# A change to a kernel

A Trainium2 kernel in Tile. Each change is traced through the code before it is run; then its result is given, and at the end why.

## The inputs

From the reference program:

~~~python
D_MODEL = 2048
BATCH = 1
SEQ = 256
DEPTH = 1
DEC_BATCH = 8
DEC_SEQ = 16
PAST_LEN = 128
CHUNK = 64
D_POOL = D_MODEL
POOL_WINDOWS = (2, 4, 8, 16)
N_POOL_GROUPS = len(POOL_WINDOWS)
POOL_GROUP = D_POOL // N_POOL_GROUPS
POOL_KEEP = max(POOL_WINDOWS) - 1
D_INNER = 2 * D_MODEL
SSD_HEAD_DIM = 64
SSD_HEADS = D_INNER // SSD_HEAD_DIM
SSD_GROUPS = 8
HEADS_PER_GROUP = SSD_HEADS // SSD_GROUPS
D_STATE = 128
CONV_W = 4
D_CONV = D_INNER + 2 * SSD_GROUPS * D_STATE
SSD_CHUNK = CHUNK
NORM_GROUP = D_INNER // SSD_GROUPS
D_FF = 4 * D_MODEL
N_BRANCH = 2
OFF_POOL = 0
OFF_Z = OFF_POOL + D_POOL
OFF_XBC = OFF_Z + D_INNER
OFF_DT = OFF_XBC + D_CONV
OFF_GATE = OFF_DT + SSD_HEADS
IN_COLS = OFF_GATE + N_BRANCH * D_MODEL
EPS = 1e-6
kernel_name = 'hybrid_pool_ssd_stream_step'
_drawn_inputs = setup_inputs
def setup_inputs(seed: int = 0) -> dict:
    key = jax.random.key(seed)
    ks = jax.random.split(key, 24)
    f32 = jnp.float32
    nrm = lambda k, shape, s: jax.random.normal(k, shape, f32) * s
    dt0 = jnp.exp(jax.random.uniform(ks[9], (DEPTH, SSD_HEADS), f32, math.log(1e-3), math.log(1e-1)))
    return {
        'x_prompt': nrm(ks[0], (BATCH, SEQ, D_MODEL), 1.0),
        'x_sample': nrm(ks[1], (DEC_BATCH, DEC_SEQ, D_MODEL), 1.0),
        'state_pool': nrm(ks[2], (DEPTH, DEC_BATCH, POOL_KEEP, D_POOL), 1.0),
        'state_conv': nrm(ks[3], (DEPTH, DEC_BATCH, CONV_W - 1, D_CONV), 1.0),
        'state_ssm': nrm(ks[4], (DEPTH, DEC_BATCH, SSD_HEADS, SSD_HEAD_DIM, D_STATE), 0.1),
        'w_in': nrm(ks[5], (DEPTH, D_MODEL, IN_COLS), D_MODEL ** -0.5),
        'pool_w': nrm(ks[6], (DEPTH, N_POOL_GROUPS, POOL_GROUP, POOL_GROUP), POOL_GROUP ** -0.5),
        'pool_scale': 1.0 + nrm(ks[7], (DEPTH, D_POOL), 0.1),
        'conv_w': nrm(ks[8], (DEPTH, CONV_W, D_CONV), CONV_W ** -0.5),
        'conv_b': nrm(ks[10], (DEPTH, D_CONV), 0.01),
        'dt_bias': dt0 + jnp.log(-jnp.expm1(-dt0)),
        'a_log': jnp.log(jax.random.uniform(ks[11], (DEPTH, SSD_HEADS), f32, 1.0, 16.0)),
        'd_skip': 1.0 + nrm(ks[12], (DEPTH, SSD_HEADS), 0.1),
        'ssd_norm': 1.0 + nrm(ks[13], (DEPTH, D_INNER), 0.1),
        'w_pool_proj': nrm(ks[14], (DEPTH, D_POOL, D_MODEL), D_POOL ** -0.5),
        'w_ssd_proj': nrm(ks[15], (DEPTH, D_INNER, D_MODEL), D_INNER ** -0.5),
        'w_out': nrm(ks[16], (DEPTH, D_MODEL, D_MODEL), D_MODEL ** -0.5),
        'g_mix_pre': 1.0 + nrm(ks[17], (DEPTH, D_MODEL), 0.1),
        'g_mix_post': 1.0 + nrm(ks[18], (DEPTH, D_MODEL), 0.1),
        'w_up': nrm(ks[19], (DEPTH, D_MODEL, D_FF), D_MODEL ** -0.5),
        'w_down': nrm(ks[20], (DEPTH, D_FF, D_MODEL), D_FF ** -0.5),
        'g_mlp_pre': 1.0 + nrm(ks[21], (DEPTH, D_MODEL), 0.1),
        'g_mlp_post': 1.0 + nrm(ks[22], (DEPTH, D_MODEL), 0.1),
    }
def setup_inputs(seed=0):
    import zlib
    import numpy as np
    out = dict(_drawn_inputs(seed))
    spreads = {}
    factors = {'conv_b': 3.425}
    for name, (base, spread) in spreads.items():
        noise = np.random.default_rng([zlib.crc32(name.encode()), seed]).standard_normal(out[name].shape)
        drawn = base * np.exp(spread * noise) if base else spread * noise
        out[name] = __import__('jax').numpy.asarray(drawn.astype(out[name].dtype))
    for name, factor in factors.items():
        out[name] = (out[name] * factor).astype(out[name].dtype)
    return out
~~~

## The kernel

This version passes the check below. Parts that the changes do not touch are left out, as marked.

~~~python
from contextlib import ExitStack, contextmanager, nullcontext
import concourse.bass as bass
import concourse.tile as tile
from concourse import mybir
F32 = mybir.dt.float32
F32R = mybir.dt.float32r
I32 = mybir.dt.int32
AF = mybir.ActivationFunctionType
ALU = mybir.AluOpType
PSUM = bass.MemoryType.PSUM
DRAM = bass.MemoryType.DRAM
P = 128
T = 384
TP = 256
NB = 8
TS_ = 16
DM = 2048
KD = DM // P
G = 8
NH = 64
EPS = 1e-6
WINDOWS = (2, 4, 8, 16)
MAGIC = 1597463007.0
NWARM = 6
C_IDENT, C_ONES, C_MASK, C_CM, C_BM = 0, 128, 256, 768, 1024
C_RC, C_SCAN, C_END = 1032, 1096, 1504
V_GPRE, V_GMLP, V_PSC, V_CW, V_CB, V_NRM, V_DSK, V_DTB, V_ALOG, V_PAR, V_END = 0, 16, 32, 48, 240, 288, 320, 352, 353, 354, 384
def build(ctx, tc, io):
    nc = tc.nc
    v, s, te, gp, sy = nc.vector, nc.scalar, nc.tensor, nc.gpsimd, nc.sync
    consts = ctx.enter_context(tc.tile_pool(name="consts", bufs=1))
    wpool = ctx.enter_context(tc.tile_pool(name="wpool", bufs=3))
    psm = ctx.enter_context(tc.tile_pool(name="psm", bufs=2, space=PSUM))
    pss = ctx.enter_context(tc.tile_pool(name="pss", bufs=6, space=PSUM))
    dram = ctx.enter_context(tc.tile_pool(name="dram", bufs=1, space=DRAM))
    cst = consts.tile([P, C_END], F32, name="cst")
    onesr = consts.tile([P, P], F32R, name="onesr")
    vec = consts.tile([P, V_END], F32, name="vec")
    ident = cst[:, C_IDENT : C_IDENT + P]
    ones = cst[:, C_ONES : C_ONES + P]
    def mmtile(name):
        return psm.tile([P, 512], F32, tag="mm", name=name)
    def sstile(name):
        return pss.tile([P, 512], F32, tag="ss", name=name)
    def behind(ins):
        return nullcontext() if ins is None else tc.issue_after(ins.ins)
    cut = [None, None]
    def wfetch(src, name):
        w = wpool.tile([P, 1024], F32, tag="w", name=f"w_{name}")
        sy.dma_start(w, src)
        return w, name
    def wsplit(f):
        w, name = f
        h = wpool.tile([P, 1024], F32R, tag="wh", name=f"wh_{name}")
        l = wpool.tile([P, 1024], F32R, tag="wl", name=f"wl_{name}")
        cut[0] = s.activation(h, w, AF.Copy)
        cut[1] = v.tensor_tensor(l, w, h.bitcast(F32), ALU.subtract)
        return h, l
    def dve_later():
        return behind(cut[1])
    @contextmanager
    def later():
        with behind(cut[0]), behind(cut[1]):
            yield
    def wload(src, name):
        return wsplit(wfetch(src, name))
    def woven(a):
        return a.rearrange("p (a n) -> p n a", a=2)
    def pairs(a):
        return a.rearrange("p (n a) -> p n a", a=2)
    def even_odd(a):
        return a.rearrange("p (n a) -> p a n", a=2)
    def halves(a):
        return a.rearrange("p (a n) -> p a n", a=2)
    def mm3w(out, wh, wl, xh, xl, first, last):
        return mm3(pairs(out), wh, wl, woven(xh), woven(xl), first, last)
    def mm3(out, wh, wl, xh, xl, first, last, **how):
        te.matmul(out, wh, xh, start=first, stop=False, **how)
        te.matmul(out, wh, xl, start=False, stop=False, **how)
        return te.matmul(out, wl, xh, start=False, stop=last, **how)
    last = [None]
    bank = [mmtile]
    chain = [False]
    def half(o, q, wl_, rhs):
        h, l = wl_
        with behind(last[0] if chain[0] else None):
            for k in range(8):
                i = q * 8 + k
                c = slice(k * P, k * P + P)
                ins = mm3w(o, h[:, c], l[:, c], rhs[i][0], rhs[i][1], i == 0, i == len(rhs) - 1)
        last[0] = ins
    queue, ready = [], []
    def take(src, name):
        if not queue and not ready:
            return wload(src, name)
        while queue and len(ready) < 3:
            ready.append((queue[0][1], wload(*queue.pop(0))))
        got, hl = ready.pop(0)
        assert got == name, (got, name)
        return hl
    steps = []
    def tick():
        for todo in steps:
            todo.pop(0)()
        steps[:] = [todo for todo in steps if todo]
    def proj(units, rhs, name, hook=None):
        o = bank[0](f"pj_{name}")[:, :T]
        for q, src in enumerate(units):
            half(o, q, take(src, f"{name}_{q}"), rhs)
            if hook:
                hook()
            tick()
        return o
    def moving(o, units, lhs, tail, done, pool=None, own=0, hook=None, mid=None, held=None):
        nk = 2 * len(units)
        n = len(units)
        def mm(b, wh, wl, k, k2):
            t = slice(b * P, b * P + P)
            c = slice(k2 * 512, k2 * 512 + 512)
            mh, ml = lhs[k][0][:, t], lhs[k][1][:, t]
            out, vh, vl = pairs(o[b]), woven(wh[:, c]), woven(wl[:, c])
            te.matmul(out, mh, vh, start=k == 0 and b != held, stop=False, skip_group_check=b == held)
            te.matmul(out, mh, vl, start=False, stop=False, skip_group_check=b == held)
            last[0] = te.matmul(out, ml, vh, start=False, stop=k == nk - 1, skip_group_check=b == held)
# ... lines 125 to 133 left out
        for kp in range(n - own, n):
            f, name = wfetch(*units[kp])
            h = pool.tile([P, 1024], F32R, name=f"eh_{name}")
            l = pool.tile([P, 1024], F32R, name=f"el_{name}")
# ... lines 138 to 148 left out
    def three(name):
        return [sstile(f"{name}_{b}") for b in range(3)]
    def newton(y, a, hm):
        v.tensor_scalar(y.bitcast(I32), hm.bitcast(I32), -0.5, MAGIC - 2.0**22 - 2.0**30, ALU.mult, ALU.add)
        for _ in range(3):
            v.tensor_tensor(a, y, y, ALU.mult)
            v.tensor_tensor(a, a, hm, ALU.mult)
            v.scalar_tensor_tensor(out=y, in0=a, scalar=1.5, in1=y, op0=ALU.add, op1=ALU.mult)
        return y
    def norm_bc(pool, sumsq, n, name, after=None):
        h = pool.tile([P, T], F32R, tag="nr", name=f"nh_{name}", bufs=2)
        l = pool.tile([P, T], F32R, tag="nr", name=f"nl_{name}", bufs=2)
# ... lines 161 to 168 left out
        a = pool.tile([P, T], F32, tag="nr", name=f"na_{name}", bufs=2)
        y = pool.tile([P, T], F32, tag="nr", name=f"ny_{name}", bufs=2)
        return newton(y, a, hm)
    a_scr = [dram.tile([P, T], F32, name=f"a_scr{i}") for i in range(32)]
    ma_scr = [dram.tile([P, T], F32, name=f"ma_scr{i}") for i in range(KD)]
    gb_scr = [dram.tile([P, T], F32, name=f"gb_scr{i}") for i in range(KD)]
    t_scr = [dram.tile([T, P], F32, name=f"t_scr{i}") for i in range(40)]
    d_scr = dram.tile([P, NH], F32, name="d_scr")
    cum_scr = dram.tile([NH, T], F32, name="cum_scr")
    dec_scr = dram.tile([NH, NB], F32, name="dec_scr")
    win = io["w_in"]
    def in_units(i):
        return [win[i - 5, 0], win[i - 5, 1]]
    main = ExitStack()
    small = main.enter_context(tc.tile_pool(name="small", bufs=1, side="right"))
    xgp = main.enter_context(tc.tile_pool(name="xgp", bufs=1, side="right"))
    rstd = small.tile([P, T], F32, name="rstd")
    yx = small.tile([P, 56], F32, name="yx")[:, :3]
    xg, xr = [], []
    pha = ExitStack()
    pa = pha.enter_context(tc.tile_pool(name="pha", bufs=2, reuse_waits="tile"))
    warm = pa.tile([P, 512], mybir.dt.bfloat16, name="warm", bufs=1)
    XW = T + 512
    x0 = pa.tile([P, 928], F32, name="x0g", bufs=1)[:, : KD + XW]
# ... lines 193 to 202 left out
    def xload(k, n):
        x = pa.tile([P, n, XW], F32, name=f"xw{k}", bufs=1)
        for j in range(n):
            for c in (slice(0, cuts[1]), slice(cuts[1], XW)) if k == 1 else (slice(0, XW),):
                sy.dma_start(x[:, j, c], io["xw"][k + j][:, c])
            xr.append(x[:, j, :T])
        eu[k] = x[:, 0, T:] if n == 1 else x[:, :, T:]
    def tload(b):
        x = pa.tile([P, DM], F32, name=f"xt{b}", bufs=1)
        sy.dma_start(x, io["x_tok"][b])
        xs3.append(x)
# ... lines 214 to 225 left out
    def xsplit(k):
        x = xr[k]
        h = xgp.tile([P, T], F32R, name=f"xgh{k}")
        l = xgp.tile([P, T], F32R, name=f"xgl{k}")
        g1 = x0[:, k : k + 1]
        s.activation(h, x, AF.Copy, scale=g1)
        xg.append((h, l))
        return v.scalar_tensor_tensor(
            out=l, in0=x, scalar=g1, in1=h.bitcast(F32), op0=ALU.mult, op1=ALU.subtract
        )
    early = [sstile(f"pj_p{n}")[:, :T] for n in range(4)]
    turn, low = [None], [None]
    def esplit(k):
        w = eu[k]
        n = 1 if k < 4 else 2
        h = wpool.tile([P, 1024], F32R, tag="wh", name=f"wh_e{k}")[:, : n * 512]
        l = wpool.tile([P, 1024], F32R, tag="wl", name=f"wl_e{k}")[:, : n * 512]
# ... lines 243 to 272 left out
    sx, hx, ax = (pa.tile([P, 3], F32, name=f"{n}x", bufs=1) for n in ("s", "h", "a"))
    def square(b, ins):
        with behind(ins):
            s.activation(xs3[b], xs3[b], AF.Square, accum_out=sx[:, b : b + 1])
# ... lines 277 to 293 left out
    dgh = pa.tile([P, 3, P], F32R, name="dgh", bufs=1)
    dgl = pa.tile([P, 3, P], F32R, name="dgl", bufs=1)
# ... lines 296 to 308 left out
    tok = small.tile([P, 11, NH], F32, name="tok")
    decb = small.tile([P, NH, NB], F32, name="decb")
    with tc.tile_pool(name="phc", bufs=1, reuse_waits="tile") as pc, tc.tile_pool(name="phc2", bufs=2, reuse_waits="tile") as pc2:
        pst = pc.tile([P, KD, NB, 15], F32, name="pst")
        gp.dma_start(pst, io["state_pool"])
        bufs = []
        for i in range(2):
            b = pc.tile([P, 640], F32, name=f"pbuf{i}")[:, :519]
            gp.memset(b[:, :15], 0.0)
            bufs.append(b)
        A = [
            (pc.tile([P, T], F32R, name=f"ah{n}"), pc.tile([P, T], F32R, name=f"al{n}")) for n in range(KD)
        ]
        dd = [[None] * 4 for _ in range(4)]
        def pool_tile(gi, k4):
# ... lines 324 to 338 left out
            stg = pc2.tile([P, 9, 15], F32, tag="stg", name=f"pstg{k}")
            s.copy(stg[:, 0, :], bf[:, 256:271])
            s.copy(stg[:, 1:, :], sv[:, :, 16:])
            gp.dma_start(io["new_pool"][k], stg)
            def rest():
                pool_rest(gi, k4, bf)
            return rest
        def pool_rest(gi, k4, bf):
# ... lines 347 to 351 left out
            while sh < w:
                nx = pc2.tile([P, 519], F32, tag="win", name=f"win{k}_{sh}")
                lo = 2 * sh - 1
                v.tensor_tensor(nx[:, lo:], cur[:, lo:], cur[:, lo - sh : 519 - sh], ALU.add)
                cur, sh = nx, sh * 2
            d = pc2.tile([P, T], F32, tag="d", name=f"d{k}")
            v.scalar_tensor_tensor(
                out=d[:, :TP], in0=cur[:, 15:271], scalar=1.0 / w, in1=pv, op0=ALU.mult, op1=ALU.subtract
            )
            v.scalar_tensor_tensor(
                out=d[:, TP:].rearrange("p (b t) -> p b t", b=NB),
                in0=cur[:, 271:].rearrange("p (b t) -> p b t", b=NB)[:, :, 15:],
                scalar=1.0 / w,
# ... lines 365 to 367 left out
            )
            rc = cst[:, C_RC + gi * 16 : C_RC + gi * 16 + 16]
            v.tensor_tensor(d[:, :16], cur[:, 15:31], rc, ALU.mult)
            v.tensor_tensor(d[:, :16], d[:, :16], pv[:, :16], ALU.subtract)
            h = pc.tile([P, T], F32R, tag=f"dh{k4}", name=f"dh{k}", bufs=1)
            l = pc.tile([P, T], F32R, tag=f"dl{k4}", name=f"dl{k}", bufs=1)
# ... lines 374 to 376 left out
        def pool_map(gi, after=None):
            for hf in range(2):
                h, l = wload(io["pool_w"][gi, hf], f"pw{gi}_{hf}")
                for n2 in range(2):
                    n = gi * 4 + hf * 2 + n2
                    o = sstile(f"pw{n}")[:, :T]
                    with behind(after):
                        for k in range(4):
                            c = slice((n2 * 4 + k) * P, (n2 * 4 + k + 1) * P)
                            mm3w(o, h[:, c], l[:, c], dd[gi][k][0], dd[gi][k][1], k == 0, k == 3)
                    ah, al = (halves(a) for a in A[n])
                    sc = vec[:, V_PSC + n : V_PSC + n + 1]
                    s.activation(ah, even_odd(o), AF.Copy, scale=sc)
                    v.scalar_tensor_tensor(
                        out=al, in0=even_odd(o), scalar=sc, in1=ah.bitcast(F32), op0=ALU.mult, op1=ALU.subtract
                    )
        def gate_a(i):
            ps = proj([io["w_ga"][i, q] for q in range(2)], xg, f"ga{i}")
            sg = pc2.tile([P, T], F32, tag="sg", name=f"sg{i}", bufs=5)
            v.tensor_tensor(halves(sg), even_odd(ps), halves(rstd), ALU.mult)
            s.activation(sg, sg, AF.Sigmoid)
            return sg
        def pool_out(i, sg):
            ps = proj([io["w_pp"][i, q] for q in range(2)], A, f"pp{i}")
            v.tensor_tensor(halves(sg), even_odd(ps), halves(sg), ALU.mult)
            gp.dma_start(ma_scr[i], sg)
        def dt_phase(pb):
            ps = mmtile("pj_dt")[:, :T]
            for q in range(2):
                w = wpool.tile([P, 1024], F32, tag="w", name=f"w_dt{q}")
                hl = wpool.tile([P, 8, 2, NH], F32R, tag="wh", name=f"wh_dt{q}")
# ... lines 408 to 415 left out
            n64 = lambda nm: pb.tile([NH, T], F32, name=nm)
            dtb = vec[:NH, V_DTB : V_DTB + 1]
            alog = vec[:NH, V_ALOG : V_ALOG + 1]
            raw, ab, e, t1, t2, q = (n64(x) for x in ("raw", "ab", "e", "t1", "t2", "q"))
            nA = pb.tile([NH, 1], F32, name="nA")
            with behind(s.copy(halves(raw), even_odd(ps[NH:]))):
                s.activation(nA, alog, AF.Exp)
            v.tensor_tensor(halves(raw), even_odd(ps[:NH]), halves(raw), ALU.add)
            v.tensor_tensor(raw, raw, rstd[:NH], ALU.mult)
            s.activation(ab, raw, AF.Abs, bias=dtb)
# ... lines 426 to 438 left out
            v.tensor_scalar(dta, dt, nA, -1.0, ALU.mult, ALU.mult)
            v.tensor_tensor_scan(cum, cst[:NH, C_SCAN : C_SCAN + T], dta, 0.0, ALU.mult, ALU.add)
            sy.dma_start(cum_scr, cum)
            nb = n64("nb")
            tot = pb.tile([NH, 1], F32, name="tot")
            v.tensor_tensor(tot, cum[:, 127:128], cum[:, 255:256], ALU.add)
            v.tensor_scalar(nb[:, :P], cum[:, :P], cum[:, 127:128], None, ALU.subtract)
            v.tensor_scalar(we[:, :P], cum[:, :P], tot, -1.0, ALU.subtract, ALU.mult)
            v.tensor_scalar(we[:, P:TP], cum[:, P:TP], cum[:, 255:256], -1.0, ALU.subtract, ALU.mult)
            cs = cum[:, TP:].rearrange("h (b t) -> h b t", b=NB)
            last = cs[:, :, TS_ - 1 : TS_]
            v.tensor_tensor(
                we[:, TP:].rearrange("h (b t) -> h b t", b=NB), last.to_broadcast([NH, NB, TS_]), cs, ALU.subtract
            )
            s.activation(we, we, AF.Exp)
            v.tensor_tensor(dtw, dt, we, ALU.mult)
            s.activation(nb[:, TP:], cum[:, TP:], AF.Exp)
            dec = pb.tile([NH, NB], F32, name="dec")
            s.activation(dec, last.squeeze(2), AF.Exp)
            sy.dma_start(dec_scr, dec)
            sy.dma_start(decb, dec_scr.partition_broadcast(P))
            srcs = [cum[:, i * P : i * P + P] for i in range(3)] + [dt[:, i * P : i * P + P] for i in range(3)]
            srcs += [dtw[:, i * P : i * P + P] for i in range(3)] + [nb[:, :P], nb[:, TP:]]
            return srcs
        def dt_turn(srcs):
            for r in range(2):
                part = srcs[r * 8 : r * 8 + 8]
                o = sstile(f"tk{r}")
                for i, a in enumerate(part):
                    te.transpose(o[:, i * NH : i * NH + NH], a, ident[:NH, :NH])
                v.tensor_copy(
                    tok[:, r * 8 : r * 8 + len(part), :].rearrange("p a h -> p (a h)"), o[:, : len(part) * NH]
                )
        waiting = []
        for gi in range(4):
            for k4 in range(4):
                rest = pool_tile(gi, k4)
                if gi == 1 and k4 < 2:
                    waiting.append(rest)
                else:
                    rest()
                if gi and k4 == (gi == 1):
                    if gi == 1:
                        bank[0] = sstile
                        sg = []
                        for i in range(4):
                            sg.append(gate_a(i))
                            if waiting:
                                with later():
# ... lines 488 to 492 left out
        for nb in range(4):
# ... lines 494 to 499 left out
    def gate_b(i, pool, tag, hook=None):
        ps = proj([io["w_gb"][i, q] for q in range(2)], xg, f"gb{i}", hook)
        t = pool.tile([P, T], F32, tag=tag, name=f"gbt{i}")
        with later():
            v.tensor_tensor(halves(t), even_odd(ps), halves(rstd), ALU.mult)
            s.activation(t, t, AF.Sigmoid)
        gp.dma_start(gb_scr[i], t)
    with tc.tile_pool(name="phd", bufs=2, reuse_waits="tile") as pd, tc.tile_pool(
        name="phd1", bufs=1, reuse_waits="tile"
    ) as pd1:
        cst_ = pd1.tile([P, 48, 9, 3], F32, name="cstate")
        gp.dma_start(cst_, io["state_conv"])
        cbuf = []
        for i in range(3):
            b = pd1.tile([P, 24, 19], F32, name=f"cbuf{i}")
            gp.memset(b[:, 0, :3], 0.0)
            cbuf.append(b)
        seg = lambda a: a.rearrange("p (b t) -> p b t", b=24)
        ncv = [0]
        def conv_in(ui, c, hook=None):
# ... lines 520 to 522 left out
            with later():
                for a in range(2):
                    c12 = slice(a * 12, a * 12 + 12)
                    v.tensor_tensor(
                        b[:, c12, 3:],
# ... lines 528 to 531 left out
            with later() if 3 < ncv[0] <= 6 else nullcontext():
                s.copy(b[:, 16:, :3], cst_[:, c, 1:])
            s.copy(b[:, 1:16, :3], b[:, 0:15, 16:])
            s.copy(cst_[:, c], b[:, 15:, 16:])
            return b
        silu = [None]
        def taps(b, c, tag, nb):
            a = pd.tile([P, T], F32, tag="cacc", name=f"cacc{c}")
            w = lambda j: vec[:, V_CW + c * 4 + j : V_CW + c * 4 + j + 1]
            s.activation(seg(a), b[:, :, 0:16], AF.Copy, scale=w(0))
            for j in range(1, 4):
                v.scalar_tensor_tensor(
                    out=seg(a), in0=b[:, :, j : j + 16], scalar=w(j), in1=seg(a), op0=ALU.mult, op1=ALU.add
                )
            o = pd.tile([P, T], F32, tag=tag, name=f"xs{c}", bufs=nb)
            silu[0] = s.activation(o, a, AF.Silu, bias=vec[:, V_CB + c : V_CB + c + 1])
            return o
        def conv(ui, c, tag, nb, hook=None):
            return taps(conv_in(ui, c, hook), c, tag, nb)
        def doubled(o, src):
            for q in range(2):
                gp.dma_start(o[q::2], src.rearrange("(l t) n -> t l n", l=2))
        tokd = pd.tile([P, 2, NH], F32, name="tokd", bufs=1)
        gp.dma_start(d_scr, tok[:, 8])
        doubled(tokd, d_scr)
        def turned(src, i, o, od):
            xb, scr = [], t_scr[i]
            def turn():
                xb.append(pd.tile([P, T], F32, tag="xb", name=f"xb{i}"))
                v.transpose(xb[0], src)
            def spread():
                for q in range(4):
                    p32 = slice(q * 32, q * 32 + 32)
                    gp.dma_start(
                        scr[:, p32].rearrange("(j a) b -> a j b", a=32),
                        xb[0][p32].rearrange("p (j b) -> p j b", b=32),
                    )
            wait = [lambda: None] if i < 32 else []
            nb = o.shape[1]
            def fetch():
                gp.dma_start(o, scr[: nb * P].rearrange("(b t) n -> t b n", b=nb))
                doubled(od, scr[TP:])
            steps.append(wait + [turn, spread, fetch])
        def xturned(D, g, j):
            S = D.p[j // 2]
            if j % 2 == 0:
                S.xT = pd.tile([P, 2, 3, P], F32, tag="xT", name=f"xT{S.nm}", bufs=1)
                S.xD = pd.tile([P, 2, 2, P], F32, tag="xD", name=f"xD{S.nm}", bufs=1)
            turned(D.xs[j], g * 4 + j, S.xT[:, j % 2], S.xD[:, :, j % 2])
        def lump(fn):
            with behind(last[0]):
                last[0] = fn()
        class Pair:
            pass
        def pload(S):
            S.hs = pd.tile([P, NB, 2 * P], F32, tag="hs", name=f"hs{S.nm}")
            gp.dma_start(S.hs, io["ssm"][S.qd])
        def cload(S):
            S.cbcs = []
            for q in range(2):
                cbc = pd.tile([P, 2, T], F32, tag="cbc", name=f"cbc{S.nm}_{q}")
                s.dma_start(cbc, cum_scr[S.h0 + q * 2 : S.h0 + q * 2 + 2, :].partition_broadcast(P))
                S.cbcs.append(cbc)
        def t_cb(D):
            D.cb = sstile(f"cb{D.g}")
            for sb, t0, c0, n in ((0, 0, 0, 256), (1, P, 256, P), (2, TP, T, P)):
                i = te.matmul(
                    D.cb[:, c0 : c0 + n], D.BT[:, sb * P : sb * P + P], D.CT[:, t0 : t0 + n], start=True, stop=True
                )
            return i
        def t_yi(S):
            S.yi = S.py[:, 256:]
            for c in range(4):
                for r in range(2):
                    i = te.matmul(
                        S.yi[c * 32 : c * 32 + 32, :],
                        S.D.Cm[:, r, c * 32 : c * 32 + 32],
                        S.hs[:, 2 * c + r, :],
                        start=r == 0,
                        stop=r == 1,
                    )
            return i
        def t_yT(S):
            S.Ys = []
            for q in range(2):
                Y = sstile(f"Y{S.nm}_{q}")
                i = te.transpose(Y[:, TP:T], S.yis[:, q], ident)
                S.Ys.append(Y)
            return i
        def t_Y(S):
            for q, Y in enumerate(S.Ys):
                for sb, e0, c0, n in ((0, 0, 0, TP), (1, TP, P, P), (2, T, TP, P)):
                    for c in range(4):
                        i = te.matmul(
                            Y[c * 32 : c * 32 + 32, c0 : c0 + n],
                            S.xdt[:, q, sb, c * 32 : c * 32 + 32],
                            S.E[:, q * 2 + c // 2, e0 : e0 + n],
                            start=False,
                            stop=sb > 0,
                            skip_group_check=True,
                        )
            return i
        def t_pp(S, py):
            S.pp = py[:, :256]
            for b in range(2):
                for bl, xl in ((0, 0), (0, 1), (1, 0)):
                    i = te.matmul(
                        pairs(S.pp),
                        S.D.Bhl[:, bl, b, :],
                        S.xhl[:, xl, :, b, :].rearrange("p j n -> p n j"),
                        start=b + bl + xl == 0,
                        stop=b + bl == 2,
                        skip_group_check=True,
                    )
            return i
        def bside(D):
            D.Bhl = pd.tile([P, 2, 2, P], F32R, tag="Bhl", name=f"Bhl{D.g}", bufs=1)
            D.Bd = pd.tile([P, 2, 2, P], F32R, tag="Bd", name=f"Bd{D.g}", bufs=1)
            sign = vec[:, V_PAR + 1 : V_PAR + 2]
            with dve_later():
                s.activation(D.Bhl[:, 0], D.Bt, AF.Copy)
                v.tensor_tensor(D.Bhl[:, 1], D.Bt, D.Bhl[:, 0].bitcast(F32), ALU.subtract)
                s.activation(D.Bd[:, 0], D.BD, AF.Copy, scale=sign)
                v.scalar_tensor_tensor(
                    out=D.Bd[:, 1], in0=D.BD, scalar=sign, in1=D.Bd[:, 0].bitcast(F32), op0=ALU.mult, op1=ALU.subtract
                )
        def cside(D):
            D.Cm = pd.tile([P, 2, P], F32, tag="Cm", name=f"Cm{D.g}", bufs=1)
            v.tensor_tensor(
                D.Cm,
                D.CT[:, TP:].unsqueeze(1).to_broadcast([P, 2, P]),
                cst[:, C_CM : C_CM + 256].rearrange("p (a t) -> p a t", a=2),
                ALU.mult,
            )
        def mside(D):
            D.cbm = pd.tile([P, 512], F32, tag="cbm", name=f"cbm{D.g}", bufs=1)
            v.tensor_tensor(D.cbm, D.cb, cst[:, C_MASK : C_MASK + 512], ALU.mult)
        def yside(S):
            S.yis = pd.tile([P, 2, P], F32, tag="yis", name=f"yis{S.nm}", bufs=1)
            S.ready = v.tensor_tensor(
                S.yis.rearrange("p j (h q) -> p (j h) q", h=2),
                S.yi.rearrange("p (h q) -> p h q", h=4),
                tok[:, 10, S.h0 : S.h0 + 4].unsqueeze(2).to_broadcast([P, 4, 64]),
                ALU.mult,
            )
        def xside(S):
            S.xdt = pd.tile([P, 2, 3, P], F32, tag="xdt", name=f"xdt{S.nm}", bufs=1)
            for q in range(2):
                tv = S.xT[:, q].rearrange("p b (h q) -> p b h q", h=2)
                for o, i, nb in ((S.xdt, 3, 3), (S.xT, 6, 2)):
                    done = v.tensor_tensor(
                        o[:, q, :nb].rearrange("p b (h q) -> p b h q", h=2),
                        tv[:, :nb],
                        tok[:, i : i + nb, S.h0 + q * 2 : S.h0 + q * 2 + 2].unsqueeze(3).to_broadcast([P, nb, 2, 64]),
                        ALU.mult,
                    )
# ... lines 688 to 692 left out
        def hside(S):
            S.xhl = pd.tile([P, 2, 2, 2, P], F32R, tag="xhl", name=f"xhl{S.nm}", bufs=1)
            S.split = s.activation(S.xhl[:, 0], S.xT[:, :, :2], AF.Copy)
            v.tensor_tensor(S.xhl[:, 1], S.xT[:, :, :2], S.xhl[:, 0].bitcast(F32), ALU.subtract)
            S.xd = pd.tile([P, 2, 2, P], F32R, tag="xd", name=f"xd{S.nm}", bufs=1)
            with behind(S.split):
                s.activation(S.xd, S.xD, AF.Copy)
            v.scalar_tensor_tensor(
                out=S.xd,
                in0=S.xD,
                scalar=vec[:, V_PAR : V_PAR + 1],
                in1=S.xd.bitcast(F32),
                op0=ALU.mult,
                op1=ALU.subtract,
            )
        def eside(S, q):
            if q == 0:
                S.E = pd.tile([P, 4, 512], F32, tag="E", name=f"E{S.nm}", bufs=1)
            for hh in (q * 2, q * 2 + 1):
                ch = S.cbcs[q][:, hh % 2]
                for row, t0, e0 in ((0, 0, 0), (9, P, P), (1, P, TP), (2, TP, T)):
                    s.activation(
                        S.E[:, hh, e0 : e0 + P],
                        ch[:, t0 : t0 + P],
                        AF.Relu,
                        bias=tok[:, row, S.h0 + hh : S.h0 + hh + 1],
                        scale=-1.0,
                    )
        def expside(S):
            s.activation(S.E, S.E, AF.Exp, scale=-1.0)
        def fside(S, h2):
            Eq = S.E[:, h2 * 2 : h2 * 2 + 2]
            with dve_later():
                v.tensor_tensor(Eq, Eq, S.D.cbm.unsqueeze(1).to_broadcast([P, 2, 512]), ALU.mult)
        def dside(S):
            hv = S.hs.rearrange("p b (h q) -> p b h q", h=4)
            dv = decb[:, S.h0 : S.h0 + 4, :].rearrange("p h b -> p b h").unsqueeze(3)
            with dve_later():
                v.tensor_tensor(hv, hv, dv.to_broadcast([P, NB, 4, 64]), ALU.mult)
        def state(S):
            def t_su():
                su = [sstile(f"su{S.nm}_{q}") for q in range(4)]
                for l in range(2):
                    for part in range(2):
                        for q in range(4):
                            t = slice(q * 32, q * 32 + 32)
                            i = te.matmul(
                                pairs(su[q][:, l * 256 : l * 256 + 256]),
                                S.D.Bd[t, part, l],
                                S.xd[t, l].rearrange("p j n -> p n j"),
                                start=part == 0,
                                stop=part == 1,
                            )
                for q in range(4):
                    hr = S.hs[:, q::4].rearrange("p h (a n) -> p h a n", a=2)
                    v.tensor_tensor(hr, hr, su[q].rearrange("p (h n a) -> p h a n", h=2, a=2), ALU.add)
                return i
            lump(t_su)
            gp.dma_start(io["new_ssm_s"][S.qd], S.hs)
        def final(S):
            D, g = S.D, S.g
            pe = pd.tile([P, 2, P], F32, tag="pe", name=f"pe{S.nm}", bufs=1)
            s.copy(pe, even_odd(S.pp))
            s.dma_start(io["new_ssm_p"][S.qd], pe.rearrange("p j n -> p (j n)"))
            if S.jp == 0:
                D.ssum = pd.tile([P, T], F32, tag="ssum", name=f"ssum{g}", bufs=1)
            for q, j in enumerate(S.js):
                x, z = D.xs[j], D.zs[j]
                v.scalar_tensor_tensor(
                    out=x,
                    in0=x,
                    scalar=vec[:, V_DSK + g * 4 + j : V_DSK + g * 4 + j + 1],
                    in1=S.Ys[q][:, :T],
                    op0=ALU.mult,
                    op1=ALU.add,
                )
                v.tensor_tensor(z, z, x, ALU.mult)
                if j == 0:
                    s.activation(D.ssum, z, AF.Square)
                else:
                    qs = pd.tile([P, T], F32, tag="ysq", name=f"ysq{g}_{j}")
                    s.activation(qs, z, AF.Square)
                    gp.tensor_tensor(D.ssum, D.ssum, qs, ALU.add)
        def finish(D):
            bc = norm_bc(pd, D.ssum, 512, f"g{D.g}", last[0])
            for j in range(4):
                i = D.g * 4 + j
                z = D.zs[j]
                v.scalar_tensor_tensor(
                    out=z, in0=z, scalar=vec[:, V_NRM + i : V_NRM + i + 1], in1=bc, op0=ALU.mult, op1=ALU.mult
                )
                gp.dma_start(a_scr[i], z)
        def pair(D, jp):
            S = Pair()
            S.D, S.g, S.jp, S.js = D, D.g, jp, (jp * 2, jp * 2 + 1)
            S.nm, S.qd = f"{D.g}_{jp}", D.g * 2 + jp
            S.h0 = S.qd * 4
            return S
        chain[0] = True
        for g in range(G):
            cs = [g * 4, 32 + g, g * 4 + 1, 40 + g, g * 4 + 2, g * 4 + 3]
            names = [f"x{c}" for c in cs] + [f"z{g}_{j}" for j in range(4)]
            queue.extend((in_units(17 + g * 10 + i)[q], f"{nm}_{q}") for i, nm in enumerate(names) for q in range(2))
        queue.extend((io["w_gb"][i, q], f"gb{i}_{q}") for i in range(KD) for q in range(2))
        queue.extend((io["w_ssd"][i, q], f"sp{i}_{q}") for i in range(KD) for q in range(4))
        queue.extend((io["w_out"][nb, kp], f"wo{nb}_{kp}") for nb in range(4) for kp in range(8 if nb < 3 else 3))
        prev = None
        for g in range(G + 1):
            if g == G:
                S = prev.p[1]
# ... lines 803 to 809 left out
                    [lambda: fside(S, 0), lambda: fside(S, 1)],
                    [],
                ]
                def between():
                    with later():
                        for fn in work.pop(0):
                            fn()
                for i in range(4):
                    gate_b(i, pd, "cacc", between)
                py = mmtile("pp_last")
                lump(lambda: t_pp(prev.p[1], py))
                lump(lambda: t_yT(prev.p[1]))
                lump(lambda: t_Y(prev.p[1]))
                state(prev.p[1])
                final(prev.p[1])
                for i in range(4, 8):
                    gate_b(i, pd, "cacc")
                finish(prev)
                break
            u0 = 17 + g * 10
            D = Pair()
            D.g = g
            D.p = [pair(D, jp) for jp in range(2)]
            D.xs, D.zs = [], []
            b0 = conv_in(u0, g * 4)
            def first():
                D.xs.append(taps(b0, g * 4, "xs", 6))
            seen = []
            def first_behind():
                seen.append(1)
                if len(seen) == 2:
                    with later():
                        first()
                    xturned(D, g, 0)
            if g:
                first()
                xside(prev.p[1])
                hside(prev.p[1])
                xturned(D, g, 0)
                eside(prev.p[1], 0)
            D.BT = conv(u0 + 1, 32 + g, "BT", 2, None if g else first_behind)
            D.Bt = pd.tile([P, 2, P], F32, tag="Bt", name=f"Bt{g}", bufs=1)
            D.BD = pd.tile([P, 2, P], F32, tag="BD", name=f"BD{g}", bufs=1)
            turned(D.BT, 32 + g, D.Bt, D.BD)
            if g:
                eside(prev.p[1], 1)
                expside(prev.p[1])
            cload(D.p[0])
            D.xs.append(conv(u0 + 2, g * 4 + 1, "xs", 6))
            xturned(D, g, 1)
            pload(D.p[0])
            if g:
                dside(prev.p[1])
                fside(prev.p[1], 0)
            D.CT = conv(u0 + 3, 40 + g, "CT", 2)
            D.done = silu[0]
            if g:
                fside(prev.p[1], 1)
            cside(D)
            b2 = conv_in(u0 + 4, g * 4 + 2)
            S = D.p[0]
            S.py = mmtile(f"py{S.nm}")
            if g:
                lump(lambda: t_pp(prev.p[1], S.py))
            lump(lambda: t_cb(D))
            if g:
                lump(lambda: t_yT(prev.p[1]))
                lump(lambda: t_Y(prev.p[1]))
            lump(lambda: t_yi(S))
            mside(D)
            yside(S)
            if g:
                state(prev.p[1])
                final(prev.p[1])
            D.xs.append(taps(b2, g * 4 + 2, "xs", 6))
            with nullcontext() if g else behind(S.ready):
                xside(S)
                hside(S)
            xturned(D, g, 2)
            D.xs.append(conv(u0 + 5, g * 4 + 3, "xs", 6))
            xturned(D, g, 3)
            with nullcontext() if g else behind(D.done):
                eside(S, 0)
            def zproj(j):
                ps = proj(in_units(u0 + 6 + j), xg, f"z{g}_{j}")
                z = pd.tile([P, T], F32, tag="zs", name=f"zs{g}_{j}", bufs=8)
                with later():
                    v.tensor_tensor(halves(z), even_odd(ps), halves(rstd), ALU.mult)
                    s.activation(z, z, AF.Silu)
                D.zs.append(z)
            zproj(0)
            with nullcontext() if g else behind(S.split):
# ... lines 902 to 907 left out
            zproj(1)
            pload(D.p[1])
            fside(S, 0)
            fside(S, 1)
            zproj(2)
            if g:
                finish(prev)
            zproj(3)
            S1 = D.p[1]
            S1.py = mmtile(f"py{S1.nm}")
            lump(lambda: t_pp(S, S1.py))
            lump(lambda: t_yT(S))
            lump(lambda: t_Y(S))
            lump(lambda: t_yi(S1))
            yside(S1)
            state(S)
            final(S)
            prev = D
        gp.dma_start(io["new_conv"], cst_)
    ms_ = []
    mpool = ExitStack()
    with ExitStack() as phe:
        pe1 = phe.enter_context(tc.tile_pool(name="phe", bufs=1, reuse_waits="tile"))
        pe2 = phe.enter_context(tc.tile_pool(name="phe2", bufs=4, reuse_waits="tile"))
        pe4 = phe.enter_context(tc.tile_pool(name="phe4", bufs=2, reuse_waits="tile"))
        ab = []
        def aload():
            for i in (len(ab), len(ab) + 1):
                a = pe2.tile([P, T], F32, tag="ar", name=f"ar{i}")
                sy.dma_start(a, a_scr[i])
                h = pe1.tile([P, T], F32R, name=f"abh{i}")
                l = pe1.tile([P, T], F32R, name=f"abl{i}")
                with later():
                    s.activation(h, a, AF.Copy)
                    v.tensor_tensor(l, a, h.bitcast(F32), ALU.subtract)
                ab.append((h, l))
        for i in range(8, KD):
            gate_b(i, pe4, "gbt", aload)
        chain[0] = False
        main.close()
        mp = mpool.enter_context(tc.tile_pool(name="mp", bufs=1, side="right", reuse_waits="tile"))
        for i in range(KD):
            ma, gb = (mp.tile([P, T], F32, tag=f"{n}r", name=f"{n}r{i}", bufs=2) for n in ("ma", "gb"))
            gp.dma_start(ma, ma_scr[i])
            gp.dma_start(gb, gb_scr[i])
            ps = proj([io["w_ssd"][i, q] for q in range(4)], ab, f"sp{i}")
            h = mp.tile([P, T], F32R, name=f"mh{i}")
            l = mp.tile([P, T], F32R, name=f"ml{i}")
            v.tensor_tensor(halves(gb), even_odd(ps), halves(gb), ALU.mult)
            v.tensor_tensor(ma, ma, gb, ALU.add)
            s.activation(h, ma, AF.Copy)
            v.tensor_tensor(l, ma, h.bitcast(F32), ALU.subtract)
            ms_.append((h, l))
    res = ctx.enter_context(tc.tile_pool(name="res", bufs=1, reuse_waits="tile"))
    x1 = res.tile([P, 3, DM], F32, name="x1")
    r2 = res.tile([P, T], F32, name="r2")
    root = [None, None]
    def postnorm(pool, st, b, name, doubled=False):
        pre, ms, rt, y = (pool.tile([P, 1], F32, tag=f"n{i}", name=f"n{i}_{name}{b}", bufs=3) for i in range(4))
# ... lines 967 to 978 left out
        return y
    blk = lambda i: slice(i * 512, i * 512 + 512)
    for b in range(3):
        sy.dma_start(x1[:, b, :], io["x_tok"][b])
    NE = 4
    pg0 = ctx.enter_context(tc.tile_pool(name="pg0", bufs=1, reuse_waits="tile"))
    xs2 = []
    def xtiles(pool, n):
        for _ in range(n):
            k = len(xs2)
            xs2.append((pool.tile([P, T], F32R, name=f"x1h{k}"), pool.tile([P, T], F32R, name=f"x1l{k}")))
    xtiles(pg0, NE)
    with tc.tile_pool(name="phf", bufs=1, side="right", reuse_waits="tile") as pf, tc.tile_pool(
        name="phf2", bufs=2, side="right", reuse_waits="tile"
    ) as pf2:
        hm = pf.tile([P, 3, DM], F32, name="hm")
        st = pf.tile([P, 3, 4], F32, name="st1")
        st2 = pf.tile([P, 3, 4], F32, name="st2")
        phk = ExitStack()
        pk = phk.enter_context(tc.tile_pool(name="phk", bufs=1, reuse_waits="tile"))
        ys = [None] * 3
        ca, cd = [None], [None]
        def act(fn):
            with behind(ca[0]):
                ca[0] = fn()
        def dve(fn):
            with behind(cd[0]):
                cd[0] = fn()
        def residual(b, i):
            xb = x1[:, b, blk(i)]
            dve(
                lambda: v.scalar_tensor_tensor(
                    out=xb, in0=hm[:, b, blk(i)], scalar=ys[b], in1=xb, op0=ALU.mult, op1=ALU.add
                )
            )
        def square(b, i):
            q = pf2.tile([P, 512], F32, tag="q", name=f"q2_{b}_{i}", bufs=1)
            act(lambda: s.activation(q, x1[:, b, blk(i)], AF.Square, accum_out=st2[:, b, i : i + 1]))
        A, L = [], []
        def turn(o, blocks, ks):
            with behind(last[0]):
                j = 0
                for k in ks:
                    for b in blocks:
                        i = te.transpose(o[:, j * P : j * P + P], x1[:, b, k * P : k * P + P], ident)
                        j += 1
            last[0] = i
        def early_turn():
            j = len(A)
            A.append(sstile(f"trm{j}"))
            turn(A[j], (0, 1), (2 * j, 2 * j + 1))
        def late_turn():
            i = len(L)
            L.append(sstile(f"trl{i}"))
            turn(L[i], (2,), range(4 * i, 4 * i + 4))
        def part(k, late):
            i = k % 4 if late else k % 2
            o = L[k // 4] if late else A[k // 2]
            t = slice(P, 192) if late else slice(0, P)
            n = P if late else TP
            g1 = vec[:, V_GMLP + k : V_GMLP + k + 1]
            h, l = (halves(a)[:, :, t] for a in xs2[k])
            return halves(o[:, i * n : i * n + n]), h, l, g1
        def hi(ks, late):
            for k in ks:
                src, h, l, g1 = part(k, late)
                act(lambda: s.activation(h, src, AF.Copy, scale=g1))
        def lo(ks, late):
            for k in ks:
                src, h, l, g1 = part(k, late)
                dve(
                    lambda: v.scalar_tensor_tensor(
                        out=l, in0=src, scalar=g1, in1=h.bitcast(F32), op0=ALU.mult, op1=ALU.subtract
                    )
                )
        def first_turns():
            early_turn()
            early_turn()
            hi(range(4), False)
            lo(range(4), False)
        for nb in range(4):
            gpo = pf2.tile([P, 512], F32, tag="gpo", name=f"gpo{nb}", bufs=1)
# ... lines 1061 to 1063 left out
            def scaled(b, nb, o, gpo):
                return v.tensor_tensor(hm[:, b, blk(nb)], o[b], gpo, ALU.mult)
            def done(b):
                q = pf2.tile([P, 512], F32, tag="q", name=f"q1_{nb}_{b}", bufs=1)
# ... lines 1068 to 1097 left out
        pga = ctx.enter_context(tc.tile_pool(name="pga", bufs=1, reuse_waits="tile"))
# ... lines 1099 to 1103 left out
        def weft(a, t):
            return halves(a)[:, :, t].rearrange("p a n -> p n a")
        def prod(ns, ks, t=slice(0, 192)):
            with behind(last[0]):
                for k in ks:
# ... lines 1109 to 1139 left out
        def chained(src, name):
            w, _ = wfetch(src, name)
            h = wpool.tile([P, 1024], F32R, tag="wh", name=f"wh_{name}")
            l = wpool.tile([P, 1024], F32R, tag="wl", name=f"wl_{name}")
            act(lambda: s.activation(h, w, AF.Copy))
            dve(lambda: v.tensor_tensor(l, w, h.bitcast(F32), ALU.subtract))
            return h, l
# ... lines 1147 to 1190 left out
        dgh = pf.tile([P, 3, P], F32R, name="dgh2")
        dgl = pf.tile([P, 3, P], F32R, name="dgl2")
# ... lines 1193 to 1209 left out
    with tc.tile_pool(name="phg", bufs=1, reuse_waits="tile") as pg, tc.tile_pool(
        name="phg2", bufs=2, reuse_waits="tile"
    ) as pg2:
        hacc = pg.tile([P, 3, DM], F32, name="hacc")
        gpo = pg.tile([P, DM], F32, name="gpo2")
        gp.dma_start(gpo, io["g_mlp_post"].partition_broadcast(P))
        s.activation(gpo, gpo, AF.Copy, scale=-0.5)
        st3 = pg.tile([P, 3, 4], F32, name="st3")
        pg.tile([P, 112], F32, name="pad_e")
        NC = 8
        for c8 in range(NC):
            hh = []
            for f8 in range(8):
                f = c8 * 8 + f8
                ps = ups[f] if f < 3 else proj([io["w_up"][f, 0], io["w_up"][f, 1]], xs2, f"up{f}")
                t = pg2.tile([P, T], F32, tag="t", name=f"ht{f}")
# ... lines 1226 to 1230 left out
                h = pg2.tile([P, T], F32R, tag=f"hh{f8}", name=f"hh{f}", bufs=1)
                l = pg2.tile([P, T], F32R, tag=f"hl{f8}", name=f"hl{f}", bufs=1)
# ... lines 1233 to 1235 left out
            for nb in range(4):
# ... lines 1237 to 1241 left out
                def done(b):
# ... lines 1243 to 1252 left out
                    q = pg2.tile([P, 512], F32, tag="q3", name=f"q3_{nb}_{b}")
# ... lines 1254 to 1257 left out
                    if b == 0:
                        pg.tile([P, 128], F32, name="pad_z")
                    z3 = pg.tile([P, 512], F32, name=f"z3_{b}")
# ... lines 1261 to 1285 left out
    same = (i[:, None] // TS_) == (i[None, :] // TS_)
# ... lines 1287 to 1302 left out
def _tiles(np, w, cols):
    kt = w.shape[0] // P
    return np.stack([w[:, c : c + P].reshape(kt // 8, 8, P, P).transpose(0, 2, 1, 3).reshape(kt // 8, P, 1024) for c in cols])
def _moving(np, w):
    r, c = w.shape
    return np.ascontiguousarray(
        w.reshape(r // 256, 2, P, c // 512, 256, 2).transpose(3, 0, 2, 1, 5, 4)
    ).reshape(c // 512, r // 256, P, 1024)
def kernel(**inputs):
# ... lines 1312 to 1323 left out
    vec = np.zeros((P, V_END), np.float32)
# ... lines 1325 to 1373 left out
    io = {k: nc.dram_tensor(k, x.shape, F32, kind="ExternalInput").ap() for k, x in d.items()}
    for k, shp in outs.items():
        io[k] = nc.dram_tensor(k, shp, F32, kind="ExternalOutput").ap()
# ... lines 1377 to 1395 left out
~~~

## The check

Each version is built for the chip and then run in the instruction-level simulator with its race detector on. The run must end, and the outputs must be finite and agree with the reference within bounds. A version can fail by a data race, a semaphore race, a deadlock, NaN or inf, wrong values, a read of memory that it has not written, or a refusal by the build. The simulator fills memory that was never written with NaN and refuses most reads of bytes that still belong to an earlier tile. Tile gives a tile its slot at its first write; tiles of one tag take their slots in the order in which the code first writes them, while other ready work may be reordered; a deadlock over slots is found when the kernel is built.

## Change 1, to the kernel above

~~~diff
--- before.py
+++ after.py
@@ -469,6 +469,10 @@
                 v.tensor_copy(
                     tok[:, r * 8 : r * 8 + len(part), :].rearrange("p a h -> p (a h)"), o[:, : len(part) * NH]
                 )
+                if r == 0:
+                    turned_ = o.rearrange("p (a h) -> p a h", a=8)[:, 1:8:3]
+                    for lo, hi in ((0, 64), (64, 0)):
+                        v.tensor_copy(tok[lo : lo + 64, 1:8:3, :], turned_[hi : hi + 64])
         waiting = []
         for gi in range(4):
             for k4 in range(4):
@@ -569,7 +573,9 @@
             wait = [lambda: None] if i < 32 else []
             nb = o.shape[1]
             def fetch():
-                gp.dma_start(o, scr[: nb * P].rearrange("(b t) n -> t b n", b=nb))
+                gp.dma_start(o[:, 0:nb:2], scr[: nb * P].rearrange("(b t) n -> t b n", b=nb)[:, 0:nb:2])
+                gp.dma_start(o[:64, 1], scr[P + 64 : TP])
+                gp.dma_start(o[64:, 1], scr[P : P + 64])
                 doubled(od, scr[TP:])
             steps.append(wait + [turn, spread, fetch])
         def xturned(D, g, j):
@@ -618,14 +624,22 @@
                 i = te.transpose(Y[:, TP:T], S.yis[:, q], ident)
                 S.Ys.append(Y)
             return i
-        def t_Y(S):
-            for q, Y in enumerate(S.Ys):
-                for sb, e0, c0, n in ((0, 0, 0, TP), (1, TP, P, P), (2, T, TP, P)):
-                    for c in range(4):
+        def t_Y(S, ph):
+            for sb, parts in enumerate(
+                (
+                    ((0, 0, TP, 0), (1, 64, 192, 64)),
+                    ((1, TP, P, P), (0, TP + 64, 64, 192)),
+                    ((0, T, 64, TP), (1, T + 64, 64, TP + 64)),
+                )
+            ):
+                for half, e0, n, c0 in parts:
+                    q = half ^ ph
+                    r = slice(half * 64, half * 64 + 64)
+                    for h in range(2):
                         i = te.matmul(
-                            Y[c * 32 : c * 32 + 32, c0 : c0 + n],
-                            S.xdt[:, q, sb, c * 32 : c * 32 + 32],
-                            S.E[:, q * 2 + c // 2, e0 : e0 + n],
+                            S.Ys[q][h * 64 : h * 64 + 64, c0 : c0 + n],
+                            S.xdt[r, q, sb, h * 64 : h * 64 + 64],
+                            S.E[r, q * 2 + h, e0 : e0 + n],
                             start=False,
                             stop=sb > 0,
                             skip_group_check=True,
@@ -665,7 +679,12 @@
             )
         def mside(D):
             D.cbm = pd.tile([P, 512], F32, tag="cbm", name=f"cbm{D.g}", bufs=1)
-            v.tensor_tensor(D.cbm, D.cb, cst[:, C_MASK : C_MASK + 512], ALU.mult)
+            mask = cst[:, C_MASK : C_MASK + 512]
+            v.tensor_tensor(D.cbm, D.cb, mask, ALU.mult)
+            for lo, hi in ((0, 64), (64, 0)):
+                v.tensor_tensor(
+                    D.cbm[lo : lo + 64, TP:T], D.cb[hi : hi + 64, TP:T], mask[hi : hi + 64, TP:T], ALU.mult
+                )
         def yside(S):
             S.yis = pd.tile([P, 2, P], F32, tag="yis", name=f"yis{S.nm}", bufs=1)
             S.ready = v.tensor_tensor(
@@ -819,8 +838,9 @@
                 py = mmtile("pp_last")
                 lump(lambda: t_pp(prev.p[1], py))
                 lump(lambda: t_yT(prev.p[1]))
-                lump(lambda: t_Y(prev.p[1]))
+                lump(lambda: t_Y(prev.p[1], 0))
                 state(prev.p[1])
+                lump(lambda: t_Y(prev.p[1], 1))
                 final(prev.p[1])
                 for i in range(4, 8):
                     gate_b(i, pd, "cacc")
@@ -874,8 +894,10 @@
             lump(lambda: t_cb(D))
             if g:
                 lump(lambda: t_yT(prev.p[1]))
-                lump(lambda: t_Y(prev.p[1]))
+                lump(lambda: t_Y(prev.p[1], 0))
             lump(lambda: t_yi(S))
+            if g:
+                lump(lambda: t_Y(prev.p[1], 1))
             mside(D)
             yside(S)
             if g:
@@ -917,8 +939,9 @@
             S1.py = mmtile(f"py{S1.nm}")
             lump(lambda: t_pp(S, S1.py))
             lump(lambda: t_yT(S))
-            lump(lambda: t_Y(S))
+            lump(lambda: t_Y(S, 0))
             lump(lambda: t_yi(S1))
+            lump(lambda: t_Y(S, 1))
             yside(S1)
             state(S)
             final(S)
~~~

### Trace

1. The hunks.
- `dt_turn`: two copies rewrite `tok` rows 1, 4, 7 from PSUM tile `tk0` with partition halves swapped.
- `fetch`: block 1 of `o` (xT or Bt) is loaded with token halves swapped; blocks 0 and 2 come from one strided DMA.
- `t_Y(S, ph)`: K=64, M=64 matmuls into banks `S.Ys[q]`, `q = half ^ ph`.
- `mside`: `cbm[:, 256:384]` is rewritten with halves swapped.
- Three call sites: `t_Y` splits into phases 0 and 1 around `state` or `t_yi`.

2. `dt_turn`, r=0. `part` is `srcs[0:8]`: cum 0..2, dt 0..2, dtw 0, 1. `1:8:3` gives rows 1, 4, 7, the block 1 rows of cum, dt and dtw. `o` is [128, 512] and all 8×64 columns are written by the transposes. Each copy has one PSUM input, 64 partitions, starting at 0 or 64, with an SBUF output starting at 64 or 0. Partitions come from dim 0; the later step is 192 elements inside the row. Afterwards partition p of those rows holds token 128+(p+64)%128. Rows 8, 9, 10 come from r=1 and stay unswapped; row 8 feeds `d_scr` for the sample block.

3. `fetch`. For xT, `nb`=3: `0:3:2` gives blocks 0 and 2. For Bt, `nb`=2: `0:2:2` gives block 0 only. `o[:64, 1]` takes tokens 192..255 and `o[64:, 1]` takes 128..191, the same swap as step 2. The three destinations are disjoint and together cover `o`; all read `scr` after `spread` in traced order. `doubled` reads `scr[TP:]`, untouched.

4. Readers of swapped rows. `xside` multiplies xT blocks by `tok` rows 3..5, then 6..7: block 1 meets rows 4 and 7, both swapped. `t_pp` contracts `Bhl[:, bl, 1]` with `xhl[.., 1, :]` over partitions; both carry the same permutation, so the sum holds. `eside` uses row 1 only as the bias of E columns 256..383, whose partition is the block 1 source token. Lines 688 to 692 of `xside` and 803 to 809 are left out.

5. `mside`. `t_cb` writes cb columns 256..383 from `BT[:, 128:256]`, unswapped, so the partition is the natural token. The new lines write `cbm[0:64]` from `cb[64:128]`·`mask[64:128]` and the reverse, which matches the swapped E. Is this instruction type A of the hang model? The Trainium skill, "VectorE: DVE Perf Modes", defines A by two SBUF inputs in different quadrants, and its NCC_IBIR297 compares SBUF inputs. Here `cb` is PSUM and both inputs start at `hi`, so neither condition is met.

6. Coverage of `t_Y`. For each q, the two phases give half 0 once and half 1 once.
- sb=0: half 0 (tokens 0..63) writes columns 0..255 from E 0..255. Half 1 (tokens 64..127) writes columns 64..255 from E 64..255; the skipped targets 0..63 precede those sources.
- sb=1: half 1 holds tokens 128..191, E 256..383 into columns 128..255. Half 0 holds 192..255, E 320..383 into columns 192..255; skipped targets 128..191 are causal zeros.
- sb=2: half 0 (batches 0..3), E 384..447 into 256..319; half 1, E 448..511 into 320..383. `_consts` is mostly left out; the reference and the `same` line make cross-batch terms zero.
Head `q*2+h` with xdt columns h·64.. equals the old `c // 2` mapping. The terms are complete.

7. Written bits. `t_yT` is an fp32 transpose over 128 partitions into 256..383 of each Y. The passing code relies on it leaving columns 0..255 clear and 256..383 set. Bank q gets first half=q. For q=0: phase 0 half 0 overwrites 0..255, adds at 192..255 and 256..319; phase 1 half 1 adds at 64..255, 128..255, 320..383. For q=1: phase 0 half 1 overwrites 64..255, adds at 128..255 and 320..383; phase 1 half 0 writes 0..255, overwriting 0..63 (clear) and adding on 64..255 (set). The Trainium skill, "PSUM — Partial Sum Buffer", gives this overwrite-or-add rule element by element. h=0 and h=1 write separate quadrant pairs. Between the phases `t_yi` starts groups in the `psm` bank, and `t_su` in four other `ss` tiles, so no Y bits are cleared.

8. Row tiles within a phase. ph=0: row tile 0 writes Ys[0], row tile 64 writes Ys[1]; ph=1 the reverse. Inside a phase each bank sees one row tile.

9. Row tiles across phases. Ys[0] is written by row tile 0 in phase 0 and row tile 64 in phase 1, same quadrants, overlapping columns. The same PSUM page states that two row tiles may not access one bank at once and that software must synchronise them. What orders the two? `lump` uses `issue_after`, a NoSync edge, and Tile gives two TensorE writes queue order only. Does the separator give more?
- Main sites: `t_yi` stands between: 8 fp32 matmuls with K=128, using all rows. The Trainium skill, "TensorE: Matmul & The Clock Gate", says matmuls start and end in program order, and that tiles overlap on different row groups. A full-row matmul shares rows with both phases, so on the chip it separates them in practice. It is still no semaphore. Whether a wait lands on `t_yi` depends on its inputs `Cm` and `hs`, and such a wait concerns other engines, not phase 0's completion.
- Last site (g == G): the separator is `state`, whose `t_su` matmuls are K=32 row tiles at partitions 0, 32, 64, 96, each [32, 128]×[32, 256]. None spans both halves. The sequence is phase 0, ending with half 1 into Ys[1] columns 320..383, then 16 `su` matmuls, then phase 1, opening with half 0 into Ys[1] columns 0..255. Could a wait inside `t_su` close it? The `su` tiles need slots: `pss` has 6, two held by Y, four for `su`. A slot wait is on the release of an earlier tile, whose readers predate phase 0. The `hr` adds wait on the matmuls, but phase 1 is chained behind `i`, the last matmul, not behind those adds. No printed line makes phase 1 wait for phase 0 to complete.

10. Slots. At the last site Y0, Y1 and four `su` are live: 6 of 6, and phase 1 needs no new tile. `final` now follows phase 1, which waits on nothing that `final` produces. At the main sites two Y are live as before, with `cb` beside them at the one that follows `t_cb`, and `mside` releases `cb` without depending on `su`. No cycle forms. No SBUF tile is added.

11. Weighing. Values, coverage, operands and slots close in steps 2 to 8 and 10. The open point is step 9: two row tiles write one bank with queue order and a NoSync edge only. The main sites are met first, at g=0, and have the full-row `t_yi` in between; the last site has only other row tiles in between, 16 matmuls that complete in order, which leaves the two writes far apart in time. In-order completion is the deciding fact: phase 0's last matmul ends before the 16 `su` matmuls end, and each row group used by phase 1 is first occupied by `su` matmuls issued after phase 0. Phase 1's half 0 needs rows 0..63, held by the final q=0 and q=1 `su` matmuls, which end after phase 0 ends. That closes the overlap through the stated order. The riskiest new access is phase 1's first matmul into Ys[1] at the last site, closed by `state(prev.p[1])` with `lump(t_su)` standing between the phases. The forecast is a pass, with a PSUM bank conflict as the remaining risk.

Verdict before the run: it passes the check (chance of passing: 62 in 100).

### Result

The version failed with a data race.

~~~text
PsumBankConflict: PSUM bank conflict (core 0): PE WRITE(Y0_0_1_4998) and the earlier PE WRITE(Y0_0_1_4998) both use PSUM bank 2, partitions 0-31, and nothing orders them: the earlier instruction is PE instruction #3063 and engine PE is only synchronized with PE instructions through #2996. PSUM collision: two Tensor Engine matmuls from different row tiles (stationary operands at SBUF partitions 64 and 0, tiling mode 64x64) write the same PSUM bank quadrant (partitions 0-63 and 0-63) without ordering. The PE array runs different row tiles of one tiling mode concurrently; on trn2 this is NRT error 1004 (PSUM_COLLISION) at 4 or more fp32 columns per matmul and silently wrong sums at 1-2 columns.
Prior Instruction I-5010 :  PE Matmult out=[dt.float32@Y0_0_1_4998_set+320:[[512, 64], [1, 64]]] in=[dt.float32@E0_0_4680_set+132544:[[2048, 64], [1, 64]], dt.float32@xdt0_0_4591_set+49792:[[768, 64], [1, 64]]] start_tensor_calc=False stop_tensor_calc=True tile_size=(64, 64) tile_position=(64, 0) 
Current Instruction I-5020 :  PE Matmult out=[dt.float32@Y0_0_1_4998_set:[[512, 64], [1, 256]]] in=[dt.float32@E0_0_4680_set+1024:[[2048, 64], [1, 256]], dt.float32@xdt0_0_4591_set+384:[[768, 64], [1, 64]]] start_tensor_calc=False stop_tensor_calc=False tile_size=(64, 64) tile_position=(0, 0) 
~~~

## Trying a fix

Step 9 of the trace found it: the message's row tiles at SBUF partitions 64 (I-5010, Y0_0_1 from column 320) and 0 (I-5020, columns 0 to 255) are phases 0 and 1 of `t_Y`; PE is synchronized only through #2996, before #3063. A repair needs a completion wait inside `t_Y`, covering all three sites.

~~~diff
--- before.py
+++ after.py
@@ -184,5 +184,6 @@
     xgp = main.enter_context(tc.tile_pool(name="xgp", bufs=1, side="right"))
     rstd = small.tile([P, T], F32, name="rstd")
-    yx = small.tile([P, 56], F32, name="yx")[:, :3]
+    yxw = small.tile([P, 56], F32, name="yx")
+    yx = yxw[:, :3]
     xg, xr = [], []
     pha = ExitStack()
@@ -645,4 +646,7 @@
                             skip_group_check=True,
                         )
+            if ph == 0:
+                for q, Y in enumerate(S.Ys):
+                    v.tensor_copy(yxw[:, 8 + q * 3 : 11 + q * 3], Y[:, 255:T:64])
             return i
         def t_pp(S, py):
~~~

Each copy reads columns 255, 319 and 383 of a Y. They meet phase 0's last write to either bank and phase 1's first, so Vector waits for phase 0 and PE waits for Vector. All three columns are already written, and the copies land in unused columns of `yx`, so no space is added. Left are a second fault that this one hid, such as wrong values in the swapped halves, and the unprinted lines. A pass is likelier than not. Chance of passing: 80 in 100.

The patched version passed the check.

The pass confirms that a Vector read of each Y bank between the phases gives the wait that the check wants, at all three `t_Y` sites; the patched version was not run on a chip. It cures the fault: phase 1 waits for phase 0's completion. The wait need not stand inside `t_Y`, as was said before the run: a wait for phase 0's completion between the phases at each call site would serve too. It gives up any overlap of the two phases and keeps the row tiles' overlap within a phase. No other place to mend shows in the printed lines.

## Why change 1 failed

The deciding rule is in the message and in the Trainium skill, "PSUM — Partial Sum Buffer": different row tiles of one tiling mode that write one bank and quadrant need software synchronization, even at disjoint columns. Before the change, each matmul of `t_Y` contracted over all 128 partitions, so a bank met one row tile. On a chip an overlap would be error 1004, since these matmuls write 64 columns or more; no chip run is shown.

The trace in hindsight. Step 9 found the pair and the rule, then excused the site that failed: "so on the chip it separates them in practice. It is still no semaphore." Step 11 set that caution aside for the main sites and wrote of the last site: "That closes the overlap through the stated order." It took in-order start and end, plus shared rows, for completion before a later start. The TensorE page states the order of starts and the order of ends, and describes row tiles overlapping; neither is a completion wait. The printed `lump` and `behind` show `tc.issue_after` alone, and no phase 1 operand depends on phase 0 through another engine, so the step was open at g=0.

Step 11 named the last site riskiest, yet the run stopped at g=0, which step 11 itself says is met first. The last site likely had the same fault, though no run reached it unpatched; the patched version mends it too, because its copies sit inside `t_Y`. Step 9 was right about that site: "No printed line makes phase 1 wait for phase 0 to complete." Step 11 dropped that finding without naming a wait.

To carry over. When different row tiles of one tiling mode write one PSUM bank and quadrant, as after a change that splits a matmul's contraction, look for a semaphore-backed wait from the earlier tile's completion to the later tile's start or an explicit drain between them, or give each row tile its own bank. `issue_after`, queue order and other matmuls placed in between do not count as that wait or drain.
